# A change to a kernel

A Trainium2 kernel in Tile for eight cores. Each change is traced through the code before it is run; then its result is given, and at the end why.

## The inputs

From the reference program:

~~~python
D_MODEL = 1024
BATCH = 1
SEQ = 512
DEPTH = 2
HEAD_DIM = 64
N_HEADS = D_MODEL // HEAD_DIM
MOBA_HEADS = N_HEADS // 4
DIL_HEADS = N_HEADS - MOBA_HEADS
SB_HEAD_DIM = 128
SB_HEADS = D_MODEL // SB_HEAD_DIM
MOBA_BLOCK = 256
MOBA_TOPK = 3
DILATED_PAIRS = ((128, 1), (512, 4), (2048, 16))
Q_BLOCK = 128
SB_GROUP_BLOCKS = 8
SB_CUM = 64
FFN_DIM = ((8 * D_MODEL // 3 + 127) // 128) * 128
CONV_WIDTH = 3
ROPE_THETA = 10000.0
LN_EPS = 1e-5
N_EVEN = (DEPTH + 1) // 2
N_ODD = DEPTH // 2
DEEPNORM_ALPHA = (2 * DEPTH) ** 0.25
DEEPNORM_BETA = (8 * DEPTH) ** -0.25
kernel_name = "hybrid_moba_dilated_stickbreak_convffn"
_drawn_inputs = setup_float32
def setup_float32(seed: int = 0) -> dict:
    key = jax.random.key(0)
    ks = jax.random.split(key, 20)
    D, F = D_MODEL, FFN_DIM
    sd = D ** -0.5
    def qkv_weight(k0, n):
        a, b, c = jax.random.split(k0, 3)
        wq = jax.random.normal(a, (n, D, D), jnp.float32) * sd
        wk = jax.random.normal(b, (n, D, D), jnp.float32) * sd
        wv = jax.random.normal(c, (n, D, D), jnp.float32) * sd * DEEPNORM_BETA
        return jnp.concatenate([wq, wk, wv], axis=-1)
    return {
        "x": jax.random.normal(ks[0], (BATCH, SEQ, D), jnp.float32),
        "w_qkv_ab": qkv_weight(ks[1], N_EVEN),
        "w_o_ab": jax.random.normal(ks[2], (N_EVEN, D, D), jnp.float32) * sd * DEEPNORM_BETA,
        "w_qkv_c": qkv_weight(ks[3], N_ODD),
        "w_o_c": jax.random.normal(ks[4], (N_ODD, D, D), jnp.float32) * sd * DEEPNORM_BETA,
        "ln_mix_g": 1.0 + 0.02 * jax.random.normal(ks[5], (DEPTH, D), jnp.float32),
        "ln_mix_b": 0.02 * jax.random.normal(ks[6], (DEPTH, D), jnp.float32),
        "w_up": jax.random.normal(ks[7], (DEPTH, D, 2 * F), jnp.float32) * sd * DEEPNORM_BETA,
        "conv_w": jax.random.normal(ks[8], (DEPTH, CONV_WIDTH, 2 * F), jnp.float32) * CONV_WIDTH ** -0.5,
        "conv_b": 0.01 * jax.random.normal(ks[9], (DEPTH, 2 * F), jnp.float32),
        "w_down": jax.random.normal(ks[10], (DEPTH, F, D), jnp.float32) * F ** -0.5 * DEEPNORM_BETA,
        "ln_ffn_g": 1.0 + 0.02 * jax.random.normal(ks[11], (DEPTH, D), jnp.float32),
        "ln_ffn_b": 0.02 * jax.random.normal(ks[12], (DEPTH, D), jnp.float32),
    }
def setup_float32(seed=0):
    import zlib
    import numpy as np
    out = dict(_drawn_inputs(seed))
    spreads = {}
    factors = {'conv_b': 29.443}
    for name, (base, spread) in spreads.items():
        noise = np.random.default_rng([zlib.crc32(name.encode()), seed]).standard_normal(out[name].shape)
        drawn = base * np.exp(spread * noise) if base else spread * noise
        out[name] = __import__('jax').numpy.asarray(drawn.astype(out[name].dtype))
    for name, factor in factors.items():
        out[name] = (out[name] * factor).astype(out[name].dtype)
    return out
def setup_inputs():
    return {k: jnp.asarray(v).astype(jnp.bfloat16) for k, v in setup_float32(0).items()}
~~~

## The kernel

This version passes the check below.

~~~python
import numpy as np
import ml_dtypes
from concourse import mybir, bass
import concourse.tile as tile
BF = mybir.dt.bfloat16
F32 = mybir.dt.float32
ACT = mybir.ActivationFunctionType
ALU = mybir.AluOpType
AX = mybir.AxisListType
G8 = [list(range(8))]
S, D, F = 512, 1024, 2816
FS = F // 8
ALPHA = float((2 * 2) ** 0.25)
EPS = 1e-5
NEG = -1.0e30
def input_shard_spec():
    return {}
def _tables():
    bf = ml_dtypes.bfloat16
    ident = np.eye(128, dtype=np.float32)
    rot = np.zeros((128, 128), np.float32)
    for h in range(2):
        for d in range(32):
            rot[h * 64 + d + 32, h * 64 + d] = -1.0
            rot[h * 64 + d, h * 64 + d + 32] = 1.0
    jj = np.arange(128)
    tri = np.where(jj[:, None] >= jj[None, :], -1.0, 0.0)
    ones = np.full((128, 128), -1.0)
    strict = np.where(jj[:, None] < jj[None, :], 0.0, NEG)
    mean = np.full((128, 128), 1.0 / D)
    cst = np.stack([ident, rot, tri, ones, strict, mean], 1).astype(bf)
    diff = 384 + np.arange(128)[:, None] - np.arange(512)[None, :]
    causal = diff >= 0
    cnt = ((diff <= 128) & causal).astype(np.int32) + (causal & (diff % 4 == 0)) + (causal & (diff % 16 == 0))
    lg = np.where(cnt > 0, np.log(np.maximum(cnt, 1).astype(np.float64)), NEG)
    hi = lg.astype(np.float32).astype(bf)
    lo = np.where(cnt > 0, lg - hi.astype(np.float64), 0.0).astype(np.float32).astype(bf)
    dil = np.stack([hi, lo], 1)
    mob = np.stack([np.where(causal, 0.0, NEG).astype(bf), np.zeros((128, 512), bf)], 1)
    masks = np.stack([mob, mob] + [dil] * 6, 0)
    inv = 1.0 / (10000.0 ** (np.arange(0, 64, 2, dtype=np.float32) / 64.0))
    ang = np.arange(S, dtype=np.float32)[None, :] * inv.astype(np.float32)[:, None]
    c = np.tile(np.cos(ang), (4, 1)).astype(np.float32)
    s = np.tile(np.sin(ang), (4, 1)).astype(np.float32)
    rope = np.stack([c, s], 1)
    return cst, masks, rope
def kernel(tc, ins, outs):
    import contextlib
    nc = tc.nc
    cst_np, mask_np, rope_np = _tables()
    cst_d = nc.inline_tensor(cst_np, name="cst_tab")
    mask_d = nc.inline_tensor(mask_np, name="mask_tab")
    rope_d = nc.inline_tensor(rope_np, name="rope_tab")
    x_in = ins["x"]
    out = outs[0]
    NOSYNC = mybir.DependencyInfo(mybir.DependencyClass.NoSync, mybir.DependencyReason.DATA)
    SYNC = mybir.DependencyInfo(mybir.DependencyClass.Sync, mybir.DependencyReason.DATA)
    with contextlib.ExitStack() as es:
        cp = es.enter_context(tc.sbuf_pool(name="const", bufs=1))
        wp = es.enter_context(tc.sbuf_pool(name="weights", bufs=1))
        ap = es.enter_context(tc.sbuf_pool(name="acts", bufs=1))
        w2p = es.enter_context(tc.sbuf_pool(name="work", bufs=2))
        w3p = es.enter_context(tc.sbuf_pool(name="work3", bufs=3))
        psu = es.enter_context(tc.psum_pool(name="psu", bufs=5))
        pso = es.enter_context(tc.psum_pool(name="pso", bufs=2))
        pss = es.enter_context(tc.psum_pool(name="pss", bufs=1))
        def psum_u(name, shape=(128, 512), dt=F32):
            return psu.tile(list(shape), dt, name=name, tag="u")
        cst = cp.tile([128, 6, 128], BF, name="cst")
        xall = ap.tile([128, 2, 8 * 512], BF, name="xall", tag="xall")
        xn = xall[:, 0, :].rearrange("p (t d) -> p t d", t=4)
        xo = ap.tile([64, D], BF, name="xo")
        mask = cp.tile([128, 2, 512], BF, name="mask")
        rope = cp.tile([128, 2, 512], F32, name="rope")
        nc.sync.dma_start(out=cst[:], in_=cst_d[:, :, :])
        for t in range(4):
            nc.sync.dma_start(out=xn[:, t, :], in_=x_in[0, t * 128:(t + 1) * 128, :])
        pid = nc.sync.partition_id()
        wqkv, wo, wup, wdn = [None] * 2, [None] * 2, [None] * 2, [None] * 2
        def dma(after=None, **kw):
            d = nc.sync.dma_start(**kw)
            if after is not None:
                tc.add_manual_dep(d.ins, after.ins.name, SYNC, reason="load gate")
            return d
        def load_wqkv(l, after=None, rope_first=None):
            src = ins["w_qkv_ab"] if l == 0 else ins["w_qkv_c"]
            w = wp.tile([128, 8, 3, 128], BF, name=f"wqkv{l}")
            for j in range(3):
                dma(after, out=w[:, :, j, :],
                    in_=src[0, :, bass.ds(pid * 128 + j * D, 128)].rearrange("(c p) n -> p c n", p=128))
                if j == 0 and rope_first is not None:
                    rope_first()
            wqkv[l] = w
        def load_wo(l, after=None):
            src = ins["w_o_ab"] if l == 0 else ins["w_o_c"]
            w = wp.tile([128, 8, D], BF, name=f"wo{l}", tag=f"wo{l}")
            for h in range(4):
                dma(after, out=w[:, 2 * h:2 * h + 2, :],
                    in_=src[0, 256 * h:256 * h + 256, :].rearrange("(c p) n -> p c n", p=128))
            wo[l] = w
        def load_wup(l, after=(None, None)):
            w = wp.tile([128, 8, 2, FS], BF, name=f"wup{l}")
            for j in range(2):
                dma(after[j], out=w[:, :, j, :],
                    in_=ins["w_up"][l, :, bass.ds(pid * FS + j * F, FS)].rearrange("(c p) n -> p c n", p=128))
            wup[l] = w
        def load_wdn(l, after=None):
            w = wp.tile([128, 3, D], BF, name=f"wdn{l}")
            dma(after, out=w[:, 0:2, :], in_=ins["w_down"][l, bass.ds(pid * FS, 256), :].rearrange("(j p) d -> p j d", p=128))
            dma(after, out=w[0:96, 2, :], in_=ins["w_down"][l, bass.ds(pid * FS + 256, 96), :])
            wdn[l] = w
        load_wqkv(0, rope_first=lambda: dma(out=rope[:], in_=rope_d[:, :, :]))
        dma(out=mask[:], in_=mask_d[bass.ds(pid, 1), :, :, :].rearrange("o p a b -> (o p) a b"))
        for h in range(2):
            dma(out=xo[32 * h:32 * h + 32, :], in_=x_in[0, bass.ds(pid * 32 + 256 * h, 32), :])
        prow = cp.tile([8, D], BF, name="prow")
        for i, n in enumerate(["ln_mix_g", "ln_mix_b", "ln_ffn_g", "ln_ffn_b"]):
            dma(out=prow[2 * i:2 * i + 2, :], in_=ins[n][:, :])
        crow = cp.tile([16, FS], BF, name="crow")
        for j in range(2):
            dma(out=crow[6 * j:6 * j + 6, :],
                in_=ins["conv_w"][:, :, bass.ds(pid * FS + j * F, FS)].rearrange("l j f -> (l j) f"))
            dma(out=crow[12 + 2 * j:14 + 2 * j, :], in_=ins["conv_b"][:, bass.ds(pid * FS + j * F, FS)])
        load_wo(0)
        ident = cst[:, 0, :]
        rot = cst[:, 1, :]
        tri = cst[:, 2, :]
        mones = cst[:, 3, :]
        strict = cst[:, 4, :]
        mean_w = cst[:, 5, :]
        one_t = cp.tile([128, 1], F32, name="one_t")
        nc.vector.memset(one_t[:], 1.0)
        warm = cp.tile([128, 512], BF, name="warm")
        nc.vector.memset(warm[:], 0.0)
        vpad = ap.tile([128, 4, 4, 64], BF, name="vpad")
        nc.gpsimd.memset(vpad[:], 0.0)
        qpad = ap.tile([128, 2, 512], BF, name="qpad")
        nc.gpsimd.memset(qpad[:], 0.0)
        def warmup(n, name):
            ps = psum_u(f"warm_{name}")
            for _ in range(n):
                nc.tensor.matmul(ps[:], lhsT=warm[:, 0:128], rhs=warm[:], start=True, stop=True)
        tab = {"pre": None, "name": None, "used": []}
        def table(name):
            if tab["name"] == name:
                return
            pre = nc.scalar.preload_act_table_set(name)
            for u in tab["used"]:
                tc.add_manual_dep(pre.ins, u.name, NOSYNC, reason="act table")
            tab.update(pre=pre, name=name, used=[])
        def act(o, i, func, **kw):
            table("silu_and_others" if func == ACT.Silu else "natural_log_exp_and_others")
            a_ = nc.scalar.activation(o, i, func, **kw)
            tc.add_manual_dep(a_.ins, tab["pre"].ins.name, NOSYNC, reason="act table")
            tab["used"].append(a_.ins)
            return a_
        table("natural_log_exp_and_others")
        warmup(6, "w0")
        xT = xall[:, 1, :].rearrange("p (c t) -> p c t", c=8)
        for c in range(8):
            pt = psum_u(f"xt{c}", dt=BF)
            for t in range(4):
                nc.tensor.transpose(pt[:, t * 128:(t + 1) * 128], xn[:, t, c * 128:(c + 1) * 128], ident)
            if c % 2 == 0:
                nc.vector.tensor_copy(xT[:, c, :], pt[:])
            else:
                nc.scalar.copy(xT[:, c, :], pt[:])
        par = cp.tile([128, 8, 8], F32, name="par")
        cpm = cp.tile([128, 3, 16], F32, name="cpm")
        parb = cp.tile([128, 8, 8], BF, name="parb")
        gb = cp.tile([128, 8, 8, 32], BF, name="gb")
        ub = [[ap.tile([128, 514], BF, name=f"ub{c}{j}") for j in range(2)] for c in range(3)]
        for c in range(3):
            for j in range(2):
                nc.gpsimd.memset(ub[c][j][:, 0:2], 0.0)
        res0 = [ap.tile([128, 8, 32], F32, name=f"res0{h}") for h in range(2)]
        def setup_params():
            pt = psum_u("xo_t", dt=BF)
            for c in range(8):
                nc.tensor.transpose(pt[:, c * 64:(c + 1) * 64], xo[:, c * 128:(c + 1) * 128], cst[0:64, 0, 0:64])
            pv_ = pt[:].rearrange("p (c h t) -> p c h t", c=8, h=2)
            for h in range(2):
                nc.scalar.mul(res0[h][:], pv_[:, :, h, :], ALPHA)
            pp = psum_u("pp_t", dt=BF)
            for c in range(8):
                nc.tensor.transpose(pp[:, c * 8:(c + 1) * 8], prow[:, c * 128:(c + 1) * 128], cst[0:8, 0, 0:8])
            for c in range(3):
                n = 128 if c < 2 else 96
                nc.tensor.transpose(pp[0:n, 64 + c * 16:80 + c * 16], crow[:, c * 128:c * 128 + n], cst[0:16, 0, 0:16])
            nc.vector.tensor_copy(par[:].rearrange("p a b -> p (a b)"), pp[:, 0:64])
            nc.vector.tensor_copy(cpm[:, 0:2, :].rearrange("p a b -> p (a b)"), pp[:, 64:96])
            nc.vector.tensor_copy(cpm[0:96, 2, :], pp[0:96, 96:112])
            nc.vector.tensor_copy(parb[:], par[:])
            for i in range(8):
                nc.gpsimd.tensor_copy(gb[:, i, :, :], par[:, :, i:i + 1].broadcast_to([128, 8, 32]))
        dgt = {}
        def conv_diags(l):
            c, n = 2, 96
            for j in range(2):
                for i in range(3):
                    d = cp.tile([128, 128], BF, name=f"dt{l}{j}{i}")
                    nc.vector.tensor_scalar(d[0:n, 0:n], ident[0:n, 0:n], cpm[0:n, c, 6 * j + 3 * l + i:6 * j + 3 * l + i + 1],
                                            None, op0=ALU.mult)
                    dgt[l, c, j, i] = d
        wrows = {}
        def weight_rows(name, w, gi, tiles):
            width = tiles[-1][1] + tiles[-1][2]
            t = cp.tile([2, width], BF, name=f"wr_{name}")
            ps = psum_u(f"wc_{name}")
            for i, (sl, _, n) in enumerate(tiles):
                for k in range(8):
                    nc.tensor.matmul(ps[0:n, 2 * i:2 * i + 2], lhsT=w[(slice(None), k) + sl], rhs=parb[:, k, gi:gi + 3:2],
                                     start=(k == 0), stop=(k == 7))
            cols = w2p.tile([128, 16], BF, name=f"wcs_{name}", tag="wcs")
            nt = len(tiles)
            if tiles[-1][2] == 128:
                nc.vector.tensor_copy(cols[:, 0:2 * nt], ps[:, 0:2 * nt])
            else:
                for i, (_, _, n) in enumerate(tiles):
                    nc.vector.tensor_copy(cols[0:n, 2 * i:2 * i + 2], ps[0:n, 2 * i:2 * i + 2])
            pr = psum_u(f"wt_{name}", (128, 1024), BF)
            for i, (_, c0, n) in enumerate(tiles):
                nc.tensor.transpose(pr[0:2, c0:c0 + n], cols[0:n, 2 * i:2 * i + 2], ident[0:n, 0:n])
            nc.scalar.copy(t[:], pr[0:2, 0:width])
            wrows[name] = t
        UPT = [((j, slice(c * 128, min(c * 128 + 128, FS))), j * FS + c * 128, 128 if c < 2 else 96)
               for j in range(2) for c in range(3)]
        QKT = [((j,), j * 128, 128) for j in range(3)]
        def a2a(dst, src, st):
            with tc.collective(replica_groups=G8, shared_outs=[dst], sems=1, stream=st) as cc:
                (r,) = cc.sems
                inc = cc.remote_dma_broadcast_einops(dst, src, remote_sem=r, rearrange="R p S f -> S p R f")
                cc.wait_inc(r, inc, acquire=[dst])
                return cc.last_trigger
        def allgather(dst, src, st):
            with tc.collective(replica_groups=G8, shared_outs=[dst], sems=1, stream=st) as cc:
                (r,) = cc.sems
                inc = cc.remote_dma_broadcast_einops(dst, src, remote_sem=r, repeat="R p f -> S p R f")
                cc.wait_inc(r, inc, acquire=[dst])
                return cc.last_trigger
        STR = ["sa", "sb"]
        def stats(tag, yb):
            sq = w2p.tile([128, 256], BF, name=f"sq_{tag}", tag="ln_sq")
            nc.scalar.activation(sq[:], yb[:], ACT.Square)
            st = pss.tile([128, 64], F32, name=f"st_{tag}", tag="s")
            for c in range(8):
                nc.tensor.matmul(st[:, 0:32], lhsT=mean_w, rhs=yb[:, c * 32:(c + 1) * 32], start=(c == 0), stop=(c == 7))
            for c in range(8):
                nc.tensor.matmul(st[:, 32:64], lhsT=mean_w, rhs=sq[:, c * 32:(c + 1) * 32], start=(c == 0), stop=(c == 7))
            nm = w2p.tile([128, 32], F32, name=f"nm_{tag}", tag="ln_nm")
            v = w2p.tile([128, 32], F32, name=f"v_{tag}", tag="ln_v")
            nc.vector.tensor_scalar(nm[:], st[:, 0:32], -1.0, None, op0=ALU.mult)
            nc.vector.tensor_tensor(v[:], nm[:], nm[:], op=ALU.mult)
            nc.vector.tensor_tensor(v[:], st[:, 32:64], v[:], op=ALU.subtract)
            nc.vector.tensor_scalar(v[:], v[:], 0.0, EPS, op0=ALU.max, op1=ALU.add)
            act(v[:], v[:], ACT.Ln)
            return nm, v
        def norm_send(tag, h, m_ps, rx, gi, bi):
            yb = w2p.tile([128, 256], BF, name=f"yb_{tag}", tag="ln_yb")
            yg = w2p.tile([128, 256], BF, name=f"yg_{tag}", tag="ln_yg")
            xg = w2p.tile([128, 8, 8, 32], BF, name=f"xg_{tag}", tag="xg")
            sg = w2p.tile([128, 8, 48], F32, name=f"sg_{tag}", tag="lsg")
            msg = w2p.tile([128, 48], F32, name=f"msg_{tag}", tag="msg")
            rxf = rx[:].rearrange("p a b -> p (a b)")
            nc.vector.tensor_tensor(yb[:], rxf, m_ps[:, 0:256], op=ALU.add)
            nc.vector.tensor_tensor(yg[:], yb[:], gb[:, gi, :, :].rearrange("p a b -> p (a b)"), op=ALU.mult)
            with tc.collective(replica_groups=G8, shared_outs=[xg[:], sg[:]], sems=2, stream=STR[h]) as cc:
                r1, r2 = cc.sems
                xgf = xg[:].rearrange("p r c t -> p r (c t)")
                inc = cc.remote_dma_broadcast_einops(xgf, yg[:], remote_sem=r1, repeat="R p f -> S p R f")
                cc.wait_inc(r1, inc, acquire=[xg[:]])
                nm, v = stats(tag, yb)
                rstd = msg[:, 0:32]
                act(rstd, v[:], ACT.Exp, scale=-0.5)
                act(msg[:, 32:48].bitcast(BF), v[:], ACT.Exp, scale=0.5)
                nc.vector.tensor_copy(msg[0:1, 32:48].bitcast(BF), nm[0:1, :])
                inc = cc.remote_dma_broadcast_einops(sg[:], msg[:], remote_sem=r2, repeat="R p f -> S p R f")
                trig = cc.last_trigger
                cc.wait_inc(r2, inc, acquire=[sg[:]])
            yf = w2p.tile([128, 8, 32], F32, name=f"yf_{tag}", tag="ln_yf")
            nc.vector.tensor_tensor(yf[:].rearrange("p a b -> p (a b)"), rxf, m_ps[:, 0:256], op=ALU.add)
            rn = w2p.tile([128, 8, 32], F32, name=f"rn_{tag}", tag=f"ln_rn{h}")
            def residual():
                bc = [128, 8, 32]
                nc.gpsimd.tensor_tensor(yf[:], yf[:], nm[:].unsqueeze(1).broadcast_to(bc), op=ALU.add)
                nc.gpsimd.tensor_tensor(yf[:], yf[:], rstd.unsqueeze(1).broadcast_to(bc), op=ALU.mult)
                nc.gpsimd.tensor_tensor(yf[:], yf[:], gb[:, gi, :, :], op=ALU.mult)
                nc.gpsimd.tensor_tensor(yf[:], yf[:], gb[:, bi, :, :], op=ALU.add)
                nc.gpsimd.tensor_scalar(rn[:], yf[:], ALPHA, None, op0=ALU.mult)
            return rn, (xg, sg), trig, residual
        def final_norm(tag, h, m_ps, rx, gi, bi):
            yb = w2p.tile([128, 256], BF, name=f"yb_{tag}", tag="ln_yb")
            yf = w2p.tile([128, 8, 32], F32, name=f"yf_{tag}", tag="ln_yf")
            rxf = rx[:].rearrange("p a b -> p (a b)")
            nc.vector.tensor_tensor(yb[:], rxf, m_ps[:, 0:256], op=ALU.add)
            nc.vector.tensor_tensor(yf[:].rearrange("p a b -> p (a b)"), rxf, m_ps[:, 0:256], op=ALU.add)
            nm, v = stats(tag, yb)
            bc = [128, 8, 32]
            rstd = w2p.tile([128, 32], F32, name=f"rs_{tag}", tag="ln_rs")
            act(rstd[:], v[:], ACT.Exp, scale=-0.5)
            nc.vector.tensor_tensor(yf[:], yf[:], nm[:].unsqueeze(1).broadcast_to(bc), op=ALU.add)
            nc.vector.tensor_tensor(yf[:], yf[:], gb[:, gi, :, :], op=ALU.mult)
            nc.vector.tensor_tensor(yf[:], yf[:], rstd[:].unsqueeze(1).broadcast_to(bc), op=ALU.mult)
            xb = w2p.tile([128, 8, 32], BF, name=f"xb_{tag}", tag="ln_xb")
            nc.vector.tensor_tensor(xb[:], yf[:], gb[:, bi, :, :], op=ALU.add)
            return xb
        def rstd_of(sg, n=128):
            return sg[0:n, :, 0:32]
        def out_proj(l, h, o_ps, res):
            oT = w2p.tile([128, 256], BF, name=f"oT{l}{h}", tag="oT")
            nc.vector.tensor_copy(oT[:, 0:128], o_ps[:, 0:128])
            nc.scalar.copy(oT[:, 128:256], o_ps[:, 128:256])
            oA = w2p.tile([128, 8, 32], BF, name=f"oA{l}{h}", tag="oA")
            trig = a2a(oA[:], oT[:].rearrange("p (s f) -> p s f", s=8), STR[h])
            m_ps = pso.tile([128, 512], F32, name=f"m{l}{h}", tag="o")
            for c in range(8):
                for r in range(8):
                    nc.tensor.matmul(m_ps[:, c * 32:(c + 1) * 32], lhsT=wo[l][:, r, c * 128:(c + 1) * 128], rhs=oA[:, r, :],
                                     start=(r == 0), stop=(r == 7))
            return m_ps, trig
        def ffn_up(l, h, xs):
            xg, sg = xs
            hT = w2p.tile([128, 3, 256], BF, name=f"hT{l}{h}", tag="hT")
            for c in range(3):
                n = 128 if c < 2 else 96
                pss_ = []
                for j in range(2):
                    ps = psum_u(f"up{l}{h}_{c}_{j}")
                    for k in range(8):
                        nc.tensor.matmul(ps[0:n, 0:256], lhsT=wup[l][:, k, j, c * 128:c * 128 + n], rhs=xg[:, :, k, :],
                                         start=(k == 0), stop=False)
                    pss_.append(ps)
                cvs = []
                for j in range(2):
                    ps = pss_[j]
                    nc.tensor.matmul(ps[0:n, 0:256], lhsT=wrows[f"up{l}"][:, j * FS + c * 128:j * FS + c * 128 + n],
                                     rhs=sg[0:2, :, 32:48].bitcast(BF), start=False, stop=True)
                    u = ub[c][j]
                    nc.vector.tensor_tensor(u[0:n, 2 + 256 * h:258 + 256 * h].rearrange("p (r t) -> p r t", r=8),
                                            ps[0:n, 0:256].rearrange("p (r t) -> p r t", r=8), rstd_of(sg, n), op=ALU.mult)
                    w0, w1, w2 = (cpm[0:n, c, 6 * j + 3 * l + i:6 * j + 3 * l + i + 1] for i in range(3))
                    us = [u[0:n, 256 * h + i:256 * h + i + 256] for i in range(3)]
                    if c == 2:
                        for i in range(3):
                            nc.tensor.matmul(ps[0:n, 256:512], lhsT=dgt[l, c, j, i][0:n, 0:n], rhs=us[i],
                                             start=(i == 0), stop=(i == 2))
                        cvs.append(ps[0:n, 256:512])
                    else:
                        t = w3p.tile([128, 256], F32, name=f"ct{l}{h}{c}{j}", tag="ct")
                        nc.scalar.mul(t[0:n, :], us[2], w2)
                        nc.vector.scalar_tensor_tensor(t[0:n, :], us[1], w1, t[0:n, :], op0=ALU.mult, op1=ALU.add)
                        nc.vector.scalar_tensor_tensor(t[0:n, :], us[0], w0, t[0:n, :], op0=ALU.mult, op1=ALU.add)
                        cvs.append(t[0:n, :])
                cg, cv = cvs
                g = w3p.tile([128, 256], F32, name=f"sg{l}{h}_{c}", tag="sg")
                act(g[0:n, :], cg, ACT.Silu, bias=cpm[0:n, c, 12 + l:13 + l])
                nc.vector.scalar_tensor_tensor(hT[0:n, c, :], cv, cpm[0:n, c, 14 + l:15 + l], g[0:n, :], op0=ALU.add, op1=ALU.mult)
            return hT
        def ffn_down(l, h, hT):
            sb = w2p.tile([128, 8, 8, 32], BF, name=f"sb{l}{h}", tag="sb")
            rb = w2p.tile([128, 8, 8, 32], BF, name=f"rb{l}{h}", tag="rb")
            for c2 in range(4):
                ps = psum_u(f"dn{l}{h}_{c2}")
                for ci in range(2):
                    c = 2 * c2 + ci
                    for j in range(3):
                        n = 128 if j < 2 else 96
                        nc.tensor.matmul(ps[:, ci * 256:(ci + 1) * 256], lhsT=wdn[l][0:n, j, c * 128:(c + 1) * 128],
                                         rhs=hT[0:n, j, :], start=(j == 0), stop=(j == 2))
                src = ps[:].rearrange("p (c s t) -> p s c t", c=2, s=8)
                if c2 % 2 == 0:
                    nc.scalar.copy(sb[:, :, 2 * c2:2 * c2 + 2, :], src)
                else:
                    nc.vector.tensor_copy(sb[:, :, 2 * c2:2 * c2 + 2, :], src)
            trig = a2a(rb[:].rearrange("p r c t -> p r (c t)"), sb[:].rearrange("p s c t -> p s (c t)"), STR[h])
            return rb, trig
        def ffn_reduce(l, h, rb):
            m_ps = pso.tile([128, 512], F32, name=f"f{l}{h}", tag="o")
            for r in range(8):
                nc.tensor.matmul(m_ps[:, 0:256], lhsT=ident, rhs=rb[:, r, :, :].rearrange("p c t -> p (c t)"),
                                 start=(r == 0), stop=(r == 7))
            return m_ps
        def proj0(j):
            ps = psum_u(f"qk{j}")
            for k in range(8):
                nc.tensor.matmul(ps[:], lhsT=wqkv[0][:, k, j, :], rhs=xT[:, k, :], start=(k == 0), stop=(k == 7))
            c1 = w2p.tile([128, 512], BF, name=f"rc{j}", tag="spt")
            s1 = w2p.tile([128, 512], BF, name=f"rs{j}", tag="a")
            nc.vector.tensor_tensor(c1[:], ps[:], rope[:, 0, :], op=ALU.mult)
            nc.vector.tensor_tensor(s1[:], ps[:], rope[:, 1, :], op=ALU.mult)
            return c1, s1
        def rope_mm(j, cs):
            p2 = psum_u(f"rp{j}")
            nc.tensor.matmul(p2[:], lhsT=ident, rhs=cs[0][:], start=True, stop=False)
            nc.tensor.matmul(p2[:], lhsT=rot, rhs=cs[1][:], start=False, stop=True)
            return p2
        kT = ap.tile([128, 512], BF, name="kT")
        cs0 = proj0(0)
        cs1 = proj0(1)
        p2 = rope_mm(0, cs0)
        nc.scalar.mul(qpad[0:64, 0, :], p2[0:64, :], 0.125)
        nc.scalar.mul(qpad[64:128, 1, :], p2[64:128, :], 0.125)
        pv = psum_u("v0")
        for t in range(4):
            for k in range(8):
                nc.tensor.matmul(pv[:, t * 128:(t + 1) * 128], lhsT=xT[:, k, t * 128:(t + 1) * 128], rhs=wqkv[0][:, k, 2, :],
                                 start=(k == 0), stop=(k == 7))
        p2 = rope_mm(1, cs1)
        nc.scalar.copy(kT[:], p2[:])
        nc.vector.tensor_copy(vpad[:, :, 0:4:3, :], pv[:].rearrange("p (t h d) -> p t h d", t=4, h=2))
        nmx = cp.tile([128, 8], F32, name="nmx")
        sm = cp.tile([128, 8], F32, name="sm")
        rs = cp.tile([128, 8], F32, name="rsm")
        def attn0(hf):
            o_ps = pso.tile([128, 512], F32, name=f"oT0_{hf}", tag="o")
            qts = (0, 1) if hf == 0 else (2, 3)
            Ps, dgs = {}, {}
            for h in range(2):
                for qt in qts:
                    W = (qt + 1) * 128
                    s_ps = psum_u(f"s{h}{qt}")
                    c0 = (3 - qt) * 128
                    nc.tensor.matmul(s_ps[:, 0:W], lhsT=ident, rhs=mask[:, 0, c0:512], start=True, stop=False)
                    nc.tensor.matmul(s_ps[:, 0:W], lhsT=ident, rhs=mask[:, 1, c0:512], start=False, stop=False)
                    nc.tensor.matmul(s_ps[:, 0:W], lhsT=qpad[:, h, qt * 128:(qt + 1) * 128], rhs=kT[:, 0:W],
                                     start=False, stop=True)
                    i = h * 4 + qt
                    nc.vector.tensor_reduce(nmx[:, i:i + 1], s_ps[:, 0:W], axis=AX.X, op=ALU.max, negate=True)
                    P = ap.tile([128, 512], BF, name=f"P{h}{qt}", tag=f"P{h}{qt}")
                    act(P[:, 0:W], s_ps[:, 0:W], ACT.Exp, bias=nmx[:, i:i + 1], accum_out=sm[:, i:i + 1])
                    nc.vector.reciprocal(rs[:, i:i + 1], sm[:, i:i + 1])
                    dg = ap.tile([128, 128], BF, name=f"dg{h}{qt}")
                    nc.vector.tensor_scalar(dg[:], ident, rs[:, i:i + 1], None, op0=ALU.mult)
                    Ps[h, qt], dgs[h, qt] = P, dg
            nk = qts[1] + 1
            for h in range(2):
                for kb in range(nk):
                    pt2 = psum_u(f"pt{hf}{h}{kb}")
                    lo = max(kb, qts[0])
                    o0 = (lo - qts[0]) * 128
                    for qt in range(lo, qts[1] + 1):
                        nc.tensor.matmul(pt2[:, (qt - qts[0]) * 128:(qt - qts[0] + 1) * 128],
                                         lhsT=Ps[h, qt][:, kb * 128:(kb + 1) * 128], rhs=dgs[h, qt][:], start=True, stop=True)
                    PT = w3p.tile([128, 256], BF, name=f"PT{hf}{h}{kb}", tag="cc")
                    if kb % 2 == 0:
                        nc.scalar.copy(PT[:, o0:256], pt2[:, o0:256])
                    else:
                        nc.vector.tensor_copy(PT[:, o0:256], pt2[:, o0:256])
                    nc.tensor.matmul(o_ps[:, o0:256], lhsT=vpad[:, kb, 2 * h:2 * h + 2, :].rearrange("p a b -> p (a b)"),
                                     rhs=PT[:, o0:256], start=(h == 0 and kb == 0), stop=(h == 1 and kb == nk - 1),
                                     skip_group_check=True)
            return o_ps
        o_a = attn0(0)
        setup_params()
        o_b = attn0(1)
        m_a, trig_a = out_proj(0, 0, o_a, res0[0])
        load_wup(0, after=(trig_a, trig_a))
        ra, xga, _, res_a = norm_send("m00", 0, m_a, res0[0], 0, 2)
        m_b, trig_b = out_proj(0, 1, o_b, res0[1])
        load_wdn(0, after=trig_b)
        rb_, xgb, trig, res_b = norm_send("m01", 1, m_b, res0[1], 0, 2)
        weight_rows("up0", wup[0], 0, UPT)
        conv_diags(0)
        load_wqkv(1, after=trig)
        load_wo(1, after=trig)
        res_a()
        res_b()
        hTa = ffn_up(0, 0, xga)
        hTb = ffn_up(0, 1, xgb)
        pa, _ = ffn_down(0, 0, hTa)
        pb, _ = ffn_down(0, 1, hTb)
        m_a = ffn_reduce(0, 0, pa)
        ra, ga, _, res_a = norm_send("f00", 0, m_a, ra, 4, 6)
        weight_rows("qkv", wqkv[1], 4, QKT)
        m_b = ffn_reduce(0, 1, pb)
        rb_, gb_, trig, res_b = norm_send("f01", 1, m_b, rb_, 4, 6)
        load_wup(1, after=(trig, trig))
        load_wdn(1, after=trig)
        res_a()
        res_b()
        conv_diags(1)
        qT1 = ap.tile([128, 512], BF, name="qT1", tag="P00")
        kT1 = ap.tile([128, 512], BF, name="kT1", tag="P10")
        v1 = ap.tile([128, 4, 128], BF, name="v1", tag="P01")
        vT1 = ap.tile([128, 512], BF, name="vT1", tag="P11")
        def qkv1(h, xs):
            xg, sg = xs
            cs = slice(256 * h, 256 * h + 256)
            for j in range(3):
                ps = psum_u(f"qkv1_{h}{j}")
                for k in range(8):
                    nc.tensor.matmul(ps[:, 0:256], lhsT=wqkv[1][:, k, j, :], rhs=xg[:, :, k, :], start=(k == 0), stop=False)
                nc.tensor.matmul(ps[:, 0:256], lhsT=wrows["qkv"][:, j * 128:(j + 1) * 128], rhs=sg[0:2, :, 32:48].bitcast(BF),
                                 start=False, stop=True)
                dst = (qT1, kT1, vT1)[j][:, cs].rearrange("p (r t) -> p r t", r=8)
                src = ps[:, 0:256].rearrange("p (r t) -> p r t", r=8)
                if j == 0:
                    nc.vector.scalar_tensor_tensor(dst, src, float(128 ** -0.5), rstd_of(sg), op0=ALU.mult, op1=ALU.mult)
                else:
                    nc.vector.tensor_tensor(dst, src, rstd_of(sg), op=ALU.mult)
            pv1 = psum_u(f"v1p{h}", dt=BF)
            for t in range(2):
                nc.tensor.transpose(pv1[:, t * 128:(t + 1) * 128], vT1[:, (2 * h + t) * 128:(2 * h + t + 1) * 128], ident)
            nc.vector.tensor_copy(v1[:, 2 * h:2 * h + 2, :].rearrange("p a b -> p (a b)"), pv1[:, 0:256])
        def attn1(hf):
            Q0 = 256 * hf
            groups = [[1, 0]] if hf == 0 else [[3, 2], [1, 0]]
            o_ps = pso.tile([128, 512], F32, name=f"oT1_{hf}", tag="o")
            zs, spans = [], {}
            for gi, g in enumerate(groups):
                z = psum_u(f"z{hf}{gi}")
                off = 0
                for n_, kb in enumerate(g):
                    q0 = max(Q0, kb * 128)
                    wd = Q0 + 256 - q0
                    spans[kb] = (gi, off, q0, wd)
                    diag = kb * 128 >= Q0
                    if diag:
                        nc.tensor.matmul(z[:, off:off + 128], lhsT=ident, rhs=strict, start=(n_ == 0), stop=False,
                                         skip_group_check=True)
                    nc.tensor.matmul(z[:, off:off + wd], lhsT=kT1[:, kb * 128:kb * 128 + 128], rhs=qT1[:, q0:q0 + wd],
                                     start=(n_ == 0 and not diag), stop=True, skip_group_check=True)
                    off += wd
                zs.append((z, off))
            sps = []
            first = True
            for gi, g in enumerate(groups):
                z, Wt = zs[gi]
                mn = w2p.tile([128, 512], F32, name=f"mn{hf}{gi}", tag="mn")
                nc.vector.tensor_scalar(mn[:, 0:Wt], z[:, 0:Wt], 40.0, None, op0=ALU.min)
                act(mn[:, 0:Wt], mn[:, 0:Wt], ACT.Exp)
                act(mn[:, 0:Wt], mn[:, 0:Wt], ACT.Ln, bias=one_t[:])
                spt = w2p.tile([128, 512], BF, name=f"sp{hf}{gi}", tag="spt")
                nc.vector.tensor_tensor(spt[:, 0:Wt], mn[:, 0:Wt], z[:, 0:Wt], op=ALU.max)
                sps.append(spt)
                for kb in g:
                    _, off, q0, wd = spans[kb]
                    for k2 in range(kb + 1, (2 if hf == 0 else 4)):
                        gi2, off2, q2, wd2 = spans[k2]
                        nc.tensor.matmul(z[:, off + q2 - q0:off + wd], lhsT=mones, rhs=sps[gi2][:, off2:off2 + wd2],
                                         start=False, stop=False, skip_group_check=True)
                    nc.tensor.matmul(z[:, off:off + wd], lhsT=tri, rhs=spt[:, off:off + wd], start=False, stop=True,
                                     skip_group_check=True)
                a = w2p.tile([128, 512], BF, name=f"a{hf}{gi}", tag="a")
                act(a[:, 0:Wt], z[:, 0:Wt], ACT.Exp)
                for kb in g:
                    _, off, q0, wd = spans[kb]
                    nc.tensor.matmul(o_ps[:, q0 - Q0:256], lhsT=v1[:, kb, :], rhs=a[:, off:off + wd],
                                     start=first, stop=(kb == 0), skip_group_check=True)
                    first = False
            return o_ps
        qkv1(0, ga)
        o_a = attn1(0)
        qkv1(1, gb_)
        o_b = attn1(1)
        m_a, _ = out_proj(1, 0, o_a, ra)
        ra, xga, _, res_a = norm_send("m10", 0, m_a, ra, 1, 3)
        weight_rows("up1", wup[1], 1, UPT)
        m_b, _ = out_proj(1, 1, o_b, rb_)
        rb_, xgb, _, res_b = norm_send("m11", 1, m_b, rb_, 1, 3)
        res_a()
        res_b()
        hTa = ffn_up(1, 0, xga)
        hTb = ffn_up(1, 1, xgb)
        def finish(h, x4b):
            po = psum_u(f"out{h}", (128, 1024), BF)
            for c in range(8):
                nc.tensor.transpose(po[0:32, c * 128:(c + 1) * 128], x4b[:, c, :], ident)
            on = w2p.tile([32, D], BF, name=f"on{h}", tag="on")
            nc.vector.tensor_copy(on[:, 0:512], po[0:32, 0:512])
            nc.scalar.copy(on[:, 512:1024], po[0:32, 512:1024])
            og = (wp if h == 0 else ap).tile([32, 8, D], BF, name=f"og{h}", tag="wo0" if h == 0 else "xall")
            allgather(og[:], on[:], STR[h])
            nc.sync.dma_start(out=out[0, 256 * h:256 * h + 256, :].rearrange("(r t) d -> t r d", t=32), in_=og[:])
        pa, _ = ffn_down(1, 0, hTa)
        pb, _ = ffn_down(1, 1, hTb)
        m_a = ffn_reduce(1, 0, pa)
        finish(0, final_norm("f10", 0, m_a, ra, 5, 7))
        m_b = ffn_reduce(1, 1, pb)
        finish(1, final_norm("f11", 1, m_b, rb_, 5, 7))
~~~

## The check

Each version is built for the chip and then run in the instruction-level simulator with its race detector on. The run must end, and the outputs must be finite and agree with the reference within bounds. A version can fail by a data race, a semaphore race, a deadlock, NaN or inf, wrong values, a read of memory that it has not written, or a refusal by the build. The simulator fills memory that was never written with NaN and refuses most reads of bytes that still belong to an earlier tile. Tile gives a tile its slot at its first write; tiles of one tag take their slots in the order in which the code first writes them, while other ready work may be reordered; a deadlock over slots is found when the kernel is built.

## Change 1, to the kernel above

~~~diff
--- before.py
+++ after.py
@@ -82,14 +82,12 @@
             if after is not None:
                 tc.add_manual_dep(d.ins, after.ins.name, SYNC, reason="load gate")
             return d
-        def load_wqkv(l, after=None, rope_first=None):
+        def load_wqkv(l, after=None):
             src = ins["w_qkv_ab"] if l == 0 else ins["w_qkv_c"]
             w = wp.tile([128, 8, 3, 128], BF, name=f"wqkv{l}")
             for j in range(3):
                 dma(after, out=w[:, :, j, :],
                     in_=src[0, :, bass.ds(pid * 128 + j * D, 128)].rearrange("(c p) n -> p c n", p=128))
-                if j == 0 and rope_first is not None:
-                    rope_first()
             wqkv[l] = w
         def load_wo(l, after=None):
             src = ins["w_o_ab"] if l == 0 else ins["w_o_c"]
@@ -109,7 +107,8 @@
             dma(after, out=w[:, 0:2, :], in_=ins["w_down"][l, bass.ds(pid * FS, 256), :].rearrange("(j p) d -> p j d", p=128))
             dma(after, out=w[0:96, 2, :], in_=ins["w_down"][l, bass.ds(pid * FS + 256, 96), :])
             wdn[l] = w
-        load_wqkv(0, rope_first=lambda: dma(out=rope[:], in_=rope_d[:, :, :]))
+        load_wqkv(0)
+        dma(out=rope[:], in_=rope_d[:, :, :])
         dma(out=mask[:], in_=mask_d[bass.ds(pid, 1), :, :, :].rearrange("o p a b -> (o p) a b"))
         for h in range(2):
             dma(out=xo[32 * h:32 * h + 32, :], in_=x_in[0, bass.ds(pid * 32 + 256 * h, 32), :])
@@ -129,6 +128,8 @@
         strict = cst[:, 4, :]
         mean_w = cst[:, 5, :]
         one_t = cp.tile([128, 1], F32, name="one_t")
+        lna_t = cp.tile([128, 1], F32, name="lna_t")
+        nc.vector.memset(lna_t[:], float(np.log(ALPHA)))
         nc.vector.memset(one_t[:], 1.0)
         warm = cp.tile([128, 512], BF, name="warm")
         nc.vector.memset(warm[:], 0.0)
@@ -140,21 +141,11 @@
             ps = psum_u(f"warm_{name}")
             for _ in range(n):
                 nc.tensor.matmul(ps[:], lhsT=warm[:, 0:128], rhs=warm[:], start=True, stop=True)
-        tab = {"pre": None, "name": None, "used": []}
-        def table(name):
-            if tab["name"] == name:
-                return
-            pre = nc.scalar.preload_act_table_set(name)
-            for u in tab["used"]:
-                tc.add_manual_dep(pre.ins, u.name, NOSYNC, reason="act table")
-            tab.update(pre=pre, name=name, used=[])
+        pre = nc.scalar.preload_act_table_set("natural_log_exp_and_others")
         def act(o, i, func, **kw):
-            table("silu_and_others" if func == ACT.Silu else "natural_log_exp_and_others")
             a_ = nc.scalar.activation(o, i, func, **kw)
-            tc.add_manual_dep(a_.ins, tab["pre"].ins.name, NOSYNC, reason="act table")
-            tab["used"].append(a_.ins)
+            tc.add_manual_dep(a_.ins, pre.ins.name, NOSYNC, reason="act table")
             return a_
-        table("natural_log_exp_and_others")
         warmup(6, "w0")
         xT = xall[:, 1, :].rearrange("p (c t) -> p c t", c=8)
         for c in range(8):
@@ -169,6 +160,7 @@
         cpm = cp.tile([128, 3, 16], F32, name="cpm")
         parb = cp.tile([128, 8, 8], BF, name="parb")
         gb = cp.tile([128, 8, 8, 32], BF, name="gb")
+        ab = {i: cp.tile([128, 8, 32], F32, name=f"ab{i}") for i in (2, 3, 6)}
         ub = [[ap.tile([128, 514], BF, name=f"ub{c}{j}") for j in range(2)] for c in range(3)]
         for c in range(3):
             for j in range(2):
@@ -193,6 +185,8 @@
             nc.vector.tensor_copy(parb[:], par[:])
             for i in range(8):
                 nc.gpsimd.tensor_copy(gb[:, i, :, :], par[:, :, i:i + 1].broadcast_to([128, 8, 32]))
+        def alpha_rows(i):
+            nc.gpsimd.tensor_scalar(ab[i][:], par[:, :, i:i + 1].broadcast_to([128, 8, 32]), ALPHA, None, op0=ALU.mult)
         dgt = {}
         def conv_diags(l):
             c, n = 2, 96
@@ -273,6 +267,8 @@
                 rstd = msg[:, 0:32]
                 act(rstd, v[:], ACT.Exp, scale=-0.5)
                 act(msg[:, 32:48].bitcast(BF), v[:], ACT.Exp, scale=0.5)
+                ars = w2p.tile([128, 32], F32, name=f"ars_{tag}", tag="ln_ars")
+                act(ars[:], v[:], ACT.Exp, scale=-0.5, bias=lna_t[:])
                 nc.vector.tensor_copy(msg[0:1, 32:48].bitcast(BF), nm[0:1, :])
                 inc = cc.remote_dma_broadcast_einops(sg[:], msg[:], remote_sem=r2, repeat="R p f -> S p R f")
                 trig = cc.last_trigger
@@ -280,14 +276,13 @@
             yf = w2p.tile([128, 8, 32], F32, name=f"yf_{tag}", tag="ln_yf")
             nc.vector.tensor_tensor(yf[:].rearrange("p a b -> p (a b)"), rxf, m_ps[:, 0:256], op=ALU.add)
             rn = w2p.tile([128, 8, 32], F32, name=f"rn_{tag}", tag=f"ln_rn{h}")
-            def residual():
+            with tc.issue_after(trig.ins):
                 bc = [128, 8, 32]
                 nc.gpsimd.tensor_tensor(yf[:], yf[:], nm[:].unsqueeze(1).broadcast_to(bc), op=ALU.add)
-                nc.gpsimd.tensor_tensor(yf[:], yf[:], rstd.unsqueeze(1).broadcast_to(bc), op=ALU.mult)
+                nc.gpsimd.tensor_tensor(yf[:], yf[:], ars[:].unsqueeze(1).broadcast_to(bc), op=ALU.mult)
                 nc.gpsimd.tensor_tensor(yf[:], yf[:], gb[:, gi, :, :], op=ALU.mult)
-                nc.gpsimd.tensor_tensor(yf[:], yf[:], gb[:, bi, :, :], op=ALU.add)
-                nc.gpsimd.tensor_scalar(rn[:], yf[:], ALPHA, None, op0=ALU.mult)
-            return rn, (xg, sg), trig, residual
+                nc.gpsimd.tensor_tensor(rn[:], yf[:], ab[bi][:], op=ALU.add)
+            return rn, (xg, sg), trig
         def final_norm(tag, h, m_ps, rx, gi, bi):
             yb = w2p.tile([128, 256], BF, name=f"yb_{tag}", tag="ln_yb")
             yf = w2p.tile([128, 8, 32], F32, name=f"yf_{tag}", tag="ln_yf")
@@ -347,14 +342,26 @@
                         cvs.append(ps[0:n, 256:512])
                     else:
                         t = w3p.tile([128, 256], F32, name=f"ct{l}{h}{c}{j}", tag="ct")
-                        nc.scalar.mul(t[0:n, :], us[2], w2)
+                        nc.scalar.activation(t[0:n, :], us[2], ACT.Identity, scale=w2,
+                                             bias=cpm[0:n, c, 12 + 2 * j + l:13 + 2 * j + l])
                         nc.vector.scalar_tensor_tensor(t[0:n, :], us[1], w1, t[0:n, :], op0=ALU.mult, op1=ALU.add)
                         nc.vector.scalar_tensor_tensor(t[0:n, :], us[0], w0, t[0:n, :], op0=ALU.mult, op1=ALU.add)
                         cvs.append(t[0:n, :])
                 cg, cv = cvs
                 g = w3p.tile([128, 256], F32, name=f"sg{l}{h}_{c}", tag="sg")
-                act(g[0:n, :], cg, ACT.Silu, bias=cpm[0:n, c, 12 + l:13 + l])
-                nc.vector.scalar_tensor_tensor(hT[0:n, c, :], cv, cpm[0:n, c, 14 + l:15 + l], g[0:n, :], op0=ALU.add, op1=ALU.mult)
+                e = w3p.tile([128, 256], F32, name=f"se{l}{h}_{c}", tag="se")
+                if c == 2:
+                    nc.vector.tensor_scalar(g[0:n, :], cg, cpm[0:n, c, 12 + l:13 + l], -40.0, op0=ALU.add, op1=ALU.max)
+                else:
+                    nc.vector.tensor_scalar(g[0:n, :], cg, -40.0, None, op0=ALU.max)
+                act(e[0:n, :], g[0:n, :], ACT.Exp, scale=-1.0)
+                if c == 2:
+                    nc.vector.scalar_tensor_tensor(g[0:n, :], cv, cpm[0:n, c, 14 + l:15 + l], g[0:n, :], op0=ALU.add, op1=ALU.mult)
+                else:
+                    nc.vector.tensor_tensor(g[0:n, :], cv, g[0:n, :], op=ALU.mult)
+                act(e[0:n, :], e[0:n, :], ACT.Ln, bias=one_t[0:n, :])
+                act(e[0:n, :], e[0:n, :], ACT.Exp, scale=-1.0)
+                nc.vector.tensor_tensor(hT[0:n, c, :], g[0:n, :], e[0:n, :], op=ALU.mult)
             return hT
         def ffn_down(l, h, hT):
             sb = w2p.tile([128, 8, 8, 32], BF, name=f"sb{l}{h}", tag="sb")
@@ -432,6 +439,9 @@
                     dg = ap.tile([128, 128], BF, name=f"dg{h}{qt}")
                     nc.vector.tensor_scalar(dg[:], ident, rs[:, i:i + 1], None, op0=ALU.mult)
                     Ps[h, qt], dgs[h, qt] = P, dg
+            return o_ps, qts, Ps, dgs
+        def attn0_pv(hf, st_):
+            o_ps, qts, Ps, dgs = st_
             nk = qts[1] + 1
             for h in range(2):
                 for kb in range(nk):
@@ -450,35 +460,29 @@
                                      rhs=PT[:, o0:256], start=(h == 0 and kb == 0), stop=(h == 1 and kb == nk - 1),
                                      skip_group_check=True)
             return o_ps
-        o_a = attn0(0)
+        o_a = attn0_pv(0, attn0(0))
         setup_params()
-        o_b = attn0(1)
+        st_b = attn0(1)
         m_a, trig_a = out_proj(0, 0, o_a, res0[0])
         load_wup(0, after=(trig_a, trig_a))
-        ra, xga, _, res_a = norm_send("m00", 0, m_a, res0[0], 0, 2)
+        load_wdn(0, after=trig_a)
+        ra, xga, _ = norm_send("m00", 0, m_a, res0[0], 0, 2)
+        o_b = attn0_pv(1, st_b)
         m_b, trig_b = out_proj(0, 1, o_b, res0[1])
-        load_wdn(0, after=trig_b)
-        rb_, xgb, trig, res_b = norm_send("m01", 1, m_b, res0[1], 0, 2)
+        alpha_rows(2)
+        rb_, xgb, trig = norm_send("m01", 1, m_b, res0[1], 0, 2)
         weight_rows("up0", wup[0], 0, UPT)
         conv_diags(0)
         load_wqkv(1, after=trig)
         load_wo(1, after=trig)
-        res_a()
-        res_b()
         hTa = ffn_up(0, 0, xga)
+        pa, _ = ffn_down(0, 0, hTa)
+        alpha_rows(6)
+        m_a = ffn_reduce(0, 0, pa)
+        ra, ga, _ = norm_send("f00", 0, m_a, ra, 4, 6)
         hTb = ffn_up(0, 1, xgb)
-        pa, _ = ffn_down(0, 0, hTa)
         pb, _ = ffn_down(0, 1, hTb)
-        m_a = ffn_reduce(0, 0, pa)
-        ra, ga, _, res_a = norm_send("f00", 0, m_a, ra, 4, 6)
         weight_rows("qkv", wqkv[1], 4, QKT)
-        m_b = ffn_reduce(0, 1, pb)
-        rb_, gb_, trig, res_b = norm_send("f01", 1, m_b, rb_, 4, 6)
-        load_wup(1, after=(trig, trig))
-        load_wdn(1, after=trig)
-        res_a()
-        res_b()
-        conv_diags(1)
         qT1 = ap.tile([128, 512], BF, name="qT1", tag="P00")
         kT1 = ap.tile([128, 512], BF, name="kT1", tag="P10")
         v1 = ap.tile([128, 4, 128], BF, name="v1", tag="P01")
@@ -551,30 +555,35 @@
             return o_ps
         qkv1(0, ga)
         o_a = attn1(0)
+        m_b = ffn_reduce(0, 1, pb)
+        rb_, gb_, trig = norm_send("f01", 1, m_b, rb_, 4, 6)
+        load_wup(1, after=(trig, trig))
+        load_wdn(1, after=trig)
+        conv_diags(1)
+        alpha_rows(3)
+        m_a, _ = out_proj(1, 0, o_a, ra)
+        ra, xga, _ = norm_send("m10", 0, m_a, ra, 1, 3)
         qkv1(1, gb_)
         o_b = attn1(1)
-        m_a, _ = out_proj(1, 0, o_a, ra)
-        ra, xga, _, res_a = norm_send("m10", 0, m_a, ra, 1, 3)
         weight_rows("up1", wup[1], 1, UPT)
+        hTa = ffn_up(1, 0, xga)
+        pa, _ = ffn_down(1, 0, hTa)
         m_b, _ = out_proj(1, 1, o_b, rb_)
-        rb_, xgb, _, res_b = norm_send("m11", 1, m_b, rb_, 1, 3)
-        res_a()
-        res_b()
-        hTa = ffn_up(1, 0, xga)
+        rb_, xgb, _ = norm_send("m11", 1, m_b, rb_, 1, 3)
+        m_a = ffn_reduce(1, 0, pa)
+        xfa = final_norm("f10", 0, m_a, ra, 5, 7)
         hTb = ffn_up(1, 1, xgb)
+        pb, _ = ffn_down(1, 1, hTb)
         def finish(h, x4b):
             po = psum_u(f"out{h}", (128, 1024), BF)
             for c in range(8):
                 nc.tensor.transpose(po[0:32, c * 128:(c + 1) * 128], x4b[:, c, :], ident)
-            on = w2p.tile([32, D], BF, name=f"on{h}", tag="on")
+            on = w2p.tile([32, D], BF, name=f"on{h}", tag="mn")
             nc.vector.tensor_copy(on[:, 0:512], po[0:32, 0:512])
             nc.scalar.copy(on[:, 512:1024], po[0:32, 512:1024])
             og = (wp if h == 0 else ap).tile([32, 8, D], BF, name=f"og{h}", tag="wo0" if h == 0 else "xall")
             allgather(og[:], on[:], STR[h])
             nc.sync.dma_start(out=out[0, 256 * h:256 * h + 256, :].rearrange("(r t) d -> t r d", t=32), in_=og[:])
-        pa, _ = ffn_down(1, 0, hTa)
-        pb, _ = ffn_down(1, 1, hTb)
-        m_a = ffn_reduce(1, 0, pa)
-        finish(0, final_norm("f10", 0, m_a, ra, 5, 7))
+        finish(0, xfa)
         m_b = ffn_reduce(1, 1, pb)
         finish(1, final_norm("f11", 1, m_b, rb_, 5, 7))
~~~

### Trace

1. The hunks, in order.
 - `load_wqkv` loses `rope_first`; the `rope` load now follows all three `wqkv0` loads. Same bytes.
 - `lna_t` [128,1] F32 is new in `cp`, with a memset.
 - `table()` and the Silu set go; one `pre` remains for `natural_log_exp_and_others`.
 - `ab` is new: tiles `ab2`, `ab3`, `ab6`, each [128,8,32] F32, in `cp`.
 - `alpha_rows(i)` is a new GpSimd write of `ab[i]`.
 - `norm_send`: `ars` is new, tag `ln_ars`; the residual becomes inline GpSimd work under `tc.issue_after(trig.ins)` and reads `ars` and `ab[bi]`.
 - `ffn_up`: the bias folds into an Identity activation, and Silu becomes Exp, Ln, Exp with tile `e`, tag `se`.
 - `attn0` splits into scores and `attn0_pv`.
 - The two layers are reordered by half; `on` moves to tag `mn`.

2. Loads. `dma(out=rope[:], in_=rope_d[:, :, :])` still precedes `proj0`, which reads `rope`. `load_wdn(0, after=trig_a)` uses a trigger that `out_proj(0, 0, ...)` has already returned. Both close.

3. Activation table. Do all functions still fit one set? The remaining ones are Exp, Ln, Square, Identity and copies or multiplies. The Trainium skill's ScalarE page says that set holds exp and ln, and that cheap functions are filler in every set. No Silu call remains, so the removed switching has no user.

4. Silu arithmetic. For c = 0 and 1 the bias index is `12 + 2 * j + l`: j=0 gives 12+l, j=1 gives 14+l, the same columns that the old lines used. Then g = max(cg, -40), e = exp(-g), at most exp(40), about 2.4e17, finite. g becomes cv·g, e becomes ln(1+e), then exp(-e), which is the sigmoid. The product is value · gate · sigmoid(gate). For c = 2 the bias is added in `tensor_scalar` and in `scalar_tensor_tensor`; `cv` is in PSUM and `g` in SBUF, so only one tensor input comes from PSUM. `one_t[0:n, :]` has n rows. The -40 clamp changes nothing visible. Closed.

5. `ab`: who writes each tile before its first read? The only writer is
`nc.gpsimd.tensor_scalar(ab[i][:], par[:, :, i:i + 1].broadcast_to([128, 8, 32]), ALPHA, ...)` inside `alpha_rows`. `setup_params` fills `gb`, not `ab`. The reader is
`nc.gpsimd.tensor_tensor(rn[:], yf[:], ab[bi][:], op=ALU.add)`, now executed inside `norm_send` at the call.
 - bi = 6: `alpha_rows(6)` stands before `norm_send("f00", ..., 4, 6)` and before f01. In order.
 - bi = 3: `alpha_rows(3)` stands before `norm_send("m10", ..., 1, 3)` and before m11. In order.
 - bi = 2: the sequence is `norm_send("m00", 0, m_a, res0[0], 0, 2)`, then `attn0_pv(1, st_b)`, `out_proj(0, 1, ...)`, `alpha_rows(2)`, `norm_send("m01", ..., 0, 2)`. The m00 call reads `ab[2]` before any line has written it.

6. Could something defer the m00 read past `alpha_rows(2)`? The old `residual()` closure was called later as `res_a()`; that closure is gone, and the `with tc.issue_after(trig.ins):` block traces its instructions at once. The block adds ordering only behind the trigger. Dependencies come from traced access order: the read comes first, so `alpha_rows(2)` is at most a later writer that must follow it, not a producer for it. No scheduling makes the m00 read see the written values. `ab2` has its own name and one slot, and no earlier tile supplies these bytes. This is a read of a tile that was never written, on every schedule and every core.

7. What would follow in numbers: `rn` of m00 is `ra`, which feeds `yb` and `yf` of f00. NaN there would reach the output, but the read itself is met earlier. A slot is given at the first write, so the reader of `ab2` also stands ahead of its slot; the build might stop there.

8. The `o` tag, two slots. `attn0(1)` calls `pso.tile` for `oT0_1`, but its first write is in `attn0_pv(1)`. First writes: oT0_0, m00, oT0_1, m01. oT0_1 needs oT0_0's slot, free after the `oT00` copies; m01 needs a slot, and m00's is free after `yf`. Later: f00, oT1_0, f01, m10, oT1_1, m11. m10 takes oT1_0's slot after the copies in `out_proj`; f01's is read out in its `norm_send` before oT1_1. No cycle.

9. The `xg` and `lsg` tags, two slots: m00, m01, f00, f01, m10, m11. f00 waits for `ffn_up(0, 0, xga)`, placed before it; f01 waits for `ffn_up(0, 1, xgb)`, before it; m10 waits for `qkv1(0, ga)`, before it; m11 waits for `qkv1(1, gb_)`, before it. Closed.

10. The `ub` halves: `ffn_up` runs 00, 01, 10, 11, so each half 1 still finds the two carry columns of its own layer. `kT1` and `v1`: `attn1(0)` uses key blocks 0 and 1 only, written by `qkv1(0)`. Closed.

11. Space, bytes per partition, before: const 22884, weights 79872, acts 42008, work 56512, work3 7680, together 208956. Added: `ab` 3072, `lna_t` 4, `ars` 256, `se` 3072; removed: tag `on` 4096. After: 211264. The Trainium skill's SBUF page gives about 208 KiB usable, 212992. Rounding the odd sizes up to 32 bytes adds about 224. It fits, with roughly 1.5 KB left. `on` is [32,1024] BF, 2048 bytes, the same as `mn`.

12. Weighing: the order of `alpha_rows(2)` after the m00 residual is the one fault, and it is certain. The likeliest form is a read of memory never written; a build refusal, a slot deadlock or a NaN finding are lesser forms of the same read. Forecast: the check fails at the m00 read of `ab2`.

Verdict before the run: it reads memory that it has not written, or goes out of bounds (chance of passing: 3 in 100).

### Result

The version read memory that it had not written, or went out of bounds.

~~~text
concourse.bass_interp.WorkerFailure: Worker process crashed during simulation: 1 (exit code 1), 2 (exit code 1), 3 (exit code 1), 4 (exit code 1), 5 (exit code 1), 6 (exit code 1), 7 (exit code 1), 8 (exit code 1)
Worker 1 raised RuntimeError: Attempt to read data for sbuf tensor ab2_223 (id: 24) accessed memory that's uninitialized
(The other workers' errors are in this exception's `raised`, and on stderr.)
~~~

## Trying a fix

Step 5 found this fault. The message's `ab2_223` is the tile that `ab` holds under key 2; 223 and id 24 are numbers of the build. All eight workers crashed, and worker 1's text names the read that step 5 places in the m00 call, ahead of `alpha_rows(2)`.

~~~diff
--- before.py
+++ after.py
@@ -467,8 +467,8 @@
         load_wup(0, after=(trig_a, trig_a))
         load_wdn(0, after=trig_a)
+        alpha_rows(2)
         ra, xga, _ = norm_send("m00", 0, m_a, res0[0], 0, 2)
         o_b = attn0_pv(1, st_b)
         m_b, trig_b = out_proj(0, 1, o_b, res0[1])
-        alpha_rows(2)
         rb_, xgb, trig = norm_send("m01", 1, m_b, res0[1], 0, 2)
         weight_rows("up0", wup[0], 0, UPT)
~~~

With `alpha_rows(2)` traced before the m00 call, `ab2` has a producer ahead of both readers, after `setup_params` has filled `par`. Keys 6 and 3 already have theirs. No tile or byte is added. What remains is what the first failure could hide: a collective of one half now stands between work of the other half, the `o` and `xg` slots turn over in a new order, and the sigmoid is built from Exp and Ln. The trace closes these, so passing is likely. Chance of passing: 87 in 100.

The patched version passed the check.

The pass confirms the forecast: with `alpha_rows(2)` ahead of m00 nothing else in the change fails; the patched version was not run on a chip. The patch cures the fault. It gives up only the late place of that write, and straight after `setup_params()` would also do, by the code. One correction: "worker 1's text names the read" is false, as the text names the tensor, not the reading instruction. "The trace closes these" is too wide as well: steps 4, 8 and 9 treat the sigmoid and the two tags, but no step treats the order of the two halves' collectives, which only the run covers.

## Why change 1 failed

The deciding rule comes from the code and the run: a tile's dependencies follow the order in which the code traces its accesses, so a write traced after a read is no producer for it. Before the change the residual needed no such tile. It added `gb[:, bi, :, :]`, which `setup_params()` fills ahead of m00, and then multiplied by `ALPHA`.

A chip would be harmed too, by the code: m00 would add whatever bytes SBUF held, `ra` would carry them into f00, and layer 0's first half would be wrong (not run).

The trace in hindsight. The trace's forecast was right. Steps 5 and 6 decided it, and the patched version's pass bears them out. The first result settles the doubt in step 7 that "the build might stop there": the build went through and the simulator stopped. It also shows that the NaN route of step 7 was not what was met first.

Step 11 recounts as 208956 + 3072 + 4 + 256 + 3072 - 4096 = 211264, below about 212,800, a gap of about 1,500 before rounding. `ab` is 3 tiles of 1024 bytes and `se` 3 of 1024. The patch adds no tile.

Step 8 is incomplete, though right in its order, where it lists "First writes: oT0_0, m00, oT0_1, m01. [...] Later: f00, oT1_0, f01, m10, oT1_1, m11": two further `o` tiles follow, f10 before and f11 after `finish(0, xfa)`.

To carry over. When a change gives a helper a new operand tile, or makes its deferred reads inline, find the write that each read needs and check that it is traced before that read, for each index passed.
